# Reordering of the opening phase: first-pass loads, turning of the normalised x blocks, the relative-bias row, and sharing of the indexer-query copies between two engines

A Trainium2 kernel in raw Bass, reviewed for correctness before it was run.

## The reference

~~~python
import math
import jax, jax.numpy as jnp
from jax import lax
import numpy as np
D_MODEL = 1024
BATCH = 1
SEQ = 512
DEPTH = 1
CHUNK = 64
Q_BLOCK = 128
HEAD_DIM = 64
N_HEADS_SPARSE = 8
N_HEADS_SB = 8
W_SPARSE = N_HEADS_SPARSE * HEAD_DIM
W_SB = N_HEADS_SB * HEAD_DIM
N_IDX_HEADS = 8
IDX_DIM = 64
INDEX_TOPK = 256
N_BUCKETS = 32
MAX_DISTANCE = 128
D_FF = -(-8 * D_MODEL // (3 * 256)) * 256
RMS_EPS = 1e-6
IN_SIZES = (W_SPARSE, W_SPARSE, W_SPARSE,
            N_IDX_HEADS * IDX_DIM, IDX_DIM, N_IDX_HEADS,
            W_SB, W_SB, W_SB,
            D_MODEL, D_MODEL)
IN_WIDTH = sum(IN_SIZES)
kernel_name = 'hybrid_dsa_stickbreaking_block'
def rmsnorm(x, g):
    xf = x.astype(jnp.float32)
    y = xf * lax.rsqrt(jnp.mean(xf * xf, axis=-1, keepdims=True) + RMS_EPS) * g.astype(jnp.float32)
    return y.astype(x.dtype)
def split_columns(p):
    offs = np.cumsum(np.array(IN_SIZES))[:-1].tolist()
    return jnp.split(p, offs, axis=-1)
def t5_bucket(rel):
    nb = N_BUCKETS // 2
    max_exact = nb // 2
    ret = (rel > 0).astype(jnp.int32) * nb
    n = jnp.abs(rel)
    nf = jnp.maximum(n, 1).astype(jnp.float32)
    large = max_exact + (jnp.log(nf / max_exact) / math.log(MAX_DISTANCE / max_exact)
                         * (nb - max_exact)).astype(jnp.int32)
    large = jnp.minimum(large, nb - 1)
    return ret + jnp.where(n < max_exact, n, large)
def sparse_attention(q, k, v, q_idx, k_idx, w_idx, rel_bias):
    B, S, H, dh = q.shape
    top_k = min(INDEX_TOPK, S // 4)
    spos = jnp.arange(S)
    k_idx_f = k_idx.astype(jnp.float32)
    def block(blk):
        t0 = blk * Q_BLOCK
        tpos = t0 + jnp.arange(Q_BLOCK)
        qi = lax.dynamic_slice_in_dim(q_idx, t0, Q_BLOCK, axis=1).astype(jnp.float32)
        wi = lax.dynamic_slice_in_dim(w_idx, t0, Q_BLOCK, axis=1).astype(jnp.float32)
        dots = jax.nn.relu(jnp.einsum('bqhd,bsd->bqhs', qi, k_idx_f) * IDX_DIM ** -0.5)
        score = jnp.einsum('bqhs,bqh->bqs', dots, wi * N_IDX_HEADS ** -0.5)
        admissible = (spos[None, :] // CHUNK) <= (tpos[:, None] // CHUNK)
        score = jnp.where(admissible[None], score, -jnp.inf)
        top_val, top_idx = lax.top_k(score, top_k)
        valid = jnp.isfinite(top_val)
        k_sel = jax.vmap(lambda kb, ib: kb[ib])(k, top_idx).astype(jnp.float32)
        v_sel = jax.vmap(lambda vb, ib: vb[ib])(v, top_idx).astype(jnp.float32)
        qa = lax.dynamic_slice_in_dim(q, t0, Q_BLOCK, axis=1).astype(jnp.float32)
        logits = jnp.einsum('bqhd,bqkhd->bhqk', qa, k_sel) * dh ** -0.5
        rel = top_idx - tpos[None, :, None]
        bias = rel_bias.astype(jnp.float32)[t5_bucket(rel)]
        logits = logits + bias.transpose(0, 3, 1, 2)
        logits = jnp.where(valid[:, None], logits, -jnp.inf)
        p = jax.nn.softmax(logits, axis=-1)
        return jnp.einsum('bhqk,bqkhd->bqhd', p, v_sel).astype(q.dtype)
    o = lax.map(block, jnp.arange(S // Q_BLOCK))
    return o.transpose(1, 0, 2, 3, 4).reshape(B, S, H * dh)
def stick_breaking_attention(q, k, v):
    B, S, H, dh = q.shape
    spos = jnp.arange(S)
    kf = k.astype(jnp.float32)
    vf = v.astype(jnp.float32)
    def block(blk):
        t0 = blk * Q_BLOCK
        tpos = t0 + jnp.arange(Q_BLOCK)
        qb = lax.dynamic_slice_in_dim(q, t0, Q_BLOCK, axis=1).astype(jnp.float32)
        z = jnp.einsum('bqhd,bshd->bhqs', qb, kf) * dh ** -0.5
        causal = (spos[None, :] < tpos[:, None])[None, None]
        log_beta = jax.nn.log_sigmoid(z)
        log_keep = jnp.where(causal, log_beta - z, 0.0)
        between = lax.cumsum(log_keep, axis=3, reverse=True) - log_keep
        a = jnp.where(causal, jnp.exp(log_beta + between), 0.0)
        return jnp.einsum('bhqs,bshd->bqhd', a, vf).astype(q.dtype)
    o = lax.map(block, jnp.arange(S // Q_BLOCK))
    return o.transpose(1, 0, 2, 3, 4).reshape(B, S, H * dh)
def setup_inputs(seed: int = 0) -> dict:
    key = jax.random.key(seed)
    ks = jax.random.split(key, 16)
    f32 = jnp.float32
    def w(k, shape, fan_in):
        return jax.random.normal(k, shape, f32) * fan_in ** -0.5
    def gain(k):
        return 1.0 + 0.05 * jax.random.normal(k, (DEPTH, D_MODEL), f32)
    return {
        'x': jax.random.normal(ks[0], (BATCH, SEQ, D_MODEL), f32),
        'w_in': w(ks[1], (DEPTH, D_MODEL, IN_WIDTH), D_MODEL),
        'w_branch_sparse': w(ks[2], (DEPTH, W_SPARSE, D_MODEL), W_SPARSE),
        'w_branch_sb': w(ks[3], (DEPTH, W_SB, D_MODEL), W_SB),
        'w_out': w(ks[4], (DEPTH, D_MODEL, D_MODEL), D_MODEL),
        'w_gate_up': w(ks[5], (DEPTH, D_MODEL, 2 * D_FF), D_MODEL),
        'w_down': w(ks[6], (DEPTH, D_FF, D_MODEL), D_FF),
        'g_pre_mix': gain(ks[7]),
        'g_post_mix': gain(ks[8]),
        'g_pre_ffn': gain(ks[9]),
        'g_post_ffn': gain(ks[10]),
        'rel_bias': 0.5 * jax.random.normal(ks[11], (N_BUCKETS, N_HEADS_SPARSE), f32),
    }
def reference(x, w_in, w_branch_sparse, w_branch_sb, w_out, w_gate_up, w_down,
              g_pre_mix, g_post_mix, g_pre_ffn, g_post_ffn, rel_bias):
    B, S, _ = x.shape
    for l in range(DEPTH):
        h = rmsnorm(x, g_pre_mix[l])
        proj = h @ w_in[l]
        (qa, ka, va, qi, ki, wi, qb, kb, vb, gate_a, gate_b) = split_columns(proj)
        o_a = sparse_attention(
            qa.reshape(B, S, N_HEADS_SPARSE, HEAD_DIM),
            ka.reshape(B, S, N_HEADS_SPARSE, HEAD_DIM),
            va.reshape(B, S, N_HEADS_SPARSE, HEAD_DIM),
            qi.reshape(B, S, N_IDX_HEADS, IDX_DIM), ki, wi, rel_bias)
        o_b = stick_breaking_attention(
            qb.reshape(B, S, N_HEADS_SB, HEAD_DIM),
            kb.reshape(B, S, N_HEADS_SB, HEAD_DIM),
            vb.reshape(B, S, N_HEADS_SB, HEAD_DIM))
        m = (jax.nn.sigmoid(gate_a) * (o_a @ w_branch_sparse[l])
             + jax.nn.sigmoid(gate_b) * (o_b @ w_branch_sb[l]))
        x = x + rmsnorm(m @ w_out[l], g_post_mix[l])
        h = rmsnorm(x, g_pre_ffn[l])
        g, u = jnp.split(h @ w_gate_up[l], 2, axis=-1)
        x = x + rmsnorm((jax.nn.silu(g) * u) @ w_down[l], g_post_ffn[l])
    return x
_drawn_inputs = setup_inputs
def setup_inputs(seed=0):
    import zlib
    import numpy as np
    out = dict(_drawn_inputs(seed))
    spreads = {}
    factors = {}
    for name, (base, spread) in spreads.items():
        noise = np.random.default_rng([zlib.crc32(name.encode()), seed]).standard_normal(out[name].shape)
        drawn = base * np.exp(spread * noise) if base else spread * noise
        out[name] = __import__('jax').numpy.asarray(drawn.astype(out[name].dtype))
    for name, factor in factors.items():
        out[name] = (out[name] * factor).astype(out[name].dtype)
    return out
~~~

## The kernel before

This version passed the check below.

Parts that the change does not touch are left out, as marked.

~~~python
import math
from contextlib import ExitStack
import numpy as np
import concourse.bass as bass
from concourse import mybir
F32 = mybir.dt.float32
F32R = mybir.dt.float32r
ACT = mybir.ActivationFunctionType
ALU = mybir.AluOpType
P = 128
D, S = 1024, 512
KC = D // P
TB = S // P
HD = 64
HEADS = 8
PAIRS = HEADS // 2
CHUNK = 64
TOPK = min(256, S // 4)
FF = -(-8 * D // (3 * 256)) * 256
FC = FF // P
EPS = 1e-6
BUCKETS, MAX_DISTANCE = 32, 128
W = HEADS * HD
COL_QA, COL_KA, COL_VA, COL_QI = 0, W, 2 * W, 3 * W
COL_KI = 4 * W
COL_QB = COL_KI + HD + HEADS
COL_KB, COL_VB = COL_QB + W, COL_QB + 2 * W
COL_GA = COL_QB + 3 * W
COL_GB = COL_GA + D
KW = HD + HEADS
WARM = 9
RING = 4
T_QKB = 0
T_V = T_QKB + 2
T_FILL = T_V + KC
T_QKA = T_FILL + 6
T_GA = T_QKA + 2 * PAIRS
T_GB = T_GA + KC
T_BR = T_GB + KC
T_OUT = T_BR + KC
T_UP = T_OUT + KC
T_DOWN = T_UP + 2 * FC
T_END = T_DOWN + FC
PACK = {4: 0, 3: 512, 1: 896, 2: 1024}
TRI = 1280
ALL = 2 * HEADS
FILL = T_BR - T_FILL
GATES = T_GA - T_FILL
READ = PAIRS + 2
LAST = 4
REPLACED = -3.4e38
OUTSIDE = -3.0e38
MASKED = -1.0e30
FIRST_FILL = 16
STEPS = (5, 8, 1)
ROUNDS = TOPK // 8
FIRST_ROUNDS = 11
# ... lines 58 to 80 left out
def build(nc, first, gain_cols, first_kw, x, w_in, w_branch_sparse, w_branch_sb, w_out, w_gate_up, w_down,
          g_pre_mix, g_post_mix, g_pre_ffn, g_post_ffn, rel_bias, out):
    ctx = ExitStack()
    def sem(name):
        return ctx.enter_context(nc.semaphore(name))
# ... lines 86 to 173 left out
    ps = ctx.enter_context(nc.psum_tensor("ps", [P, 8, 512], F32))
    flat = ps[:, :, :].rearrange("p b n -> p (b n)")
    def bank(b, cols=512):
        return ps[:, b, 0:cols]
    Z = [2 * 512, 5 * 512]
# ... lines 179 to 184 left out
    f_dram = nc.dram_tensor("f_dram", (HEADS, 384), F32, kind="Internal").ap()
    f_copies = nc.dram_tensor("f_copies", (HEADS, P, 384), F32, kind="Internal").ap()
# ... lines 187 to 226 left out
    wbr = [w_branch_sparse[0].rearrange("(c p) n -> p c n", p=P),
           w_branch_sb[0].rearrange("(c p) n -> p c n", p=P)]
    block = ctx.enter_context(nc.Block())
    def at(i, n=1):
        return bass.ds(i, n)
    @block.sync
    def _(sp):
        def chunk_rows(c):
            if c >= RING:
                sp.wait_ge(xg_lo_done, c - RING + 1)
                sp.wait_ge(wq_lo_done, c - RING + 1)
            sp.dma_start(xf[:, c % RING, :], first[c, :, :]).then_inc(first_in[c], 16)
        sp.dma_start(xf[:, 0, 0:S], first[0, :, 0:S]).then_inc(first_in[0], 16)
        sp.dma_start(xf[:, 0, S:2 * S], first[0, :, S:2 * S]).then_inc(first_wq_in, 16)
        chunk_rows(1)
        sp.wait_ge(first_wq_in, 16)
        sp.dma_start(x_in[:, 0, :], x_rows[:, 0, :]).then_inc(x_in_got[0], 16)
        sp.dma_start(g_in[:, :], g_pre_mix[0:1, :].partition_broadcast(P)).then_inc(g_row_in, 16)
        sp.dma_start(rel_in_rows[:, :], rel_bias).then_inc(small_in, 16)
        for t in range(1, TB):
            chunk_rows(t + 1)
            sp.dma_start(x_in[:, t, :], x_rows[:, t, :]).then_inc(x_in_got[t], 16)
        for c in range(TB + 1, KC):
            chunk_rows(c)
        sp.dma_start(kw_raw[:, :, :].rearrange("p c n -> p (c n)"), first_kw).then_inc(kw_in, 16)
        def pair(d, j, src, first=None):
            if not isinstance(d, int) or d >= 2:
                sp.wait_ge(w_lo_done, (d - 1) * 2)
            if not isinstance(d, int) or d >= 1:
                sp.wait_ge(raw_in, d * 32)
            if first:
                first(d, j)
            for u in range(2):
                dst, s = src(raw[:, at((d % 2) * 2 + u), :], j, u)
                sp.dma_start(dst, s).then_inc(raw_in, 16)
        def cols(w, first, step_j, step_u):
            def src(dst, j, u):
                return dst.rearrange("p o (c n) -> p (o c) n", c=KC), w[:, :, at(first + j * step_j + u * step_u, P)]
            return src
# ... lines 266 to 275 left out
        loop(T_V, KC // 2, v_rows)
        sp.wait_ge(f_out, 1)
        sp.dma_start(f_dram, f_bias[:, :]).then_inc(f_out, 16)
        pair(T_FILL // 2, 1, heads_b)
        sp.wait_ge(f_out, 17)
        sp.dma_start(f_copies, f_dram.unsqueeze(1).to_broadcast([HEADS, P, 384])).then_inc(f_out, 16)
        def toeplitz_rows(j):
            if j >= 2:
                sp.wait_ge(bias_mask_done, j - 1)
            sp.dma_start(toeplitz[:, j % 2, :], bass.AP(
                f_copies.tensor, j * (P * 384) + (P - 1), [[383, P], [1, 2 * P]])).then_inc(toep_in[j % 2], 16)
        for j in (2, 3):
            pair(T_FILL // 2 + j - 1, j, heads_b)
        sp.wait_ge(f_out, 33)
        toeplitz_rows(0)
        toeplitz_rows(1)
# ... lines 292 to 318 left out
        sp.dma_start(g_mix_row[:, :], g_post_mix[0:1, :].partition_broadcast(P)).then_inc(g_mix_in, 16)
        sp.dma_start(x1[:, 0, :], x_rows[:, 0, :]).then_inc(x1_in[0], 16)
        sp.dma_start(g_ffn_row[:, :], g_pre_ffn[0:1, :].partition_broadcast(P)).then_inc(g_ffn_in, 16)
        sp.dma_start(x1[:, 1, :], x_rows[:, 1, :]).then_inc(x1_in[1], 16)
        pair(T_UP // 2, 0, cols(wup, 0, P, FF))
        for t in (2, 3):
            sp.dma_start(x1[:, t, :], x_rows[:, t, :]).then_inc(x1_in[t], 16)
        pair(T_UP // 2 + 1, 1, cols(wup, 0, P, FF))
        sp.dma_start(g_out_row[:, :], g_post_ffn[0:1, :].partition_broadcast(P)).then_inc(g_out_in, 16)
# ... lines 328 to 339 left out
    def _(pe):
        mm = nc.tensor.matmul
        def weights(t):
            pe.wait_ge(w_hi_done, t + 1)
            pe.wait_ge(w_lo_done, t + 1)
        def chunk_mms(acc, slot, c, first, last, a_hi_, a_lo_, hi=w_hi, lo=w_lo):
            whi_c = hi[:, slot, c * P:(c + 1) * P]
            wlo_c = lo[:, slot, c * P:(c + 1) * P]
# ... lines 348 to 354 left out
        def proj_blocks(i, t0, t1):
# ... lines 356 to 359 left out
            return ins
        def token_block(t, slot, act_hi_, act_lo_, first, last, hi=w_hi, lo=w_lo):
            for p, (a, w) in enumerate(((act_hi_, hi), (act_hi_, lo), (act_lo_, hi))):
                for n in range(2):
                    ins = mm(bank(2 * t + n), a[:, t * P:(t + 1) * P], w[:, slot, n * 512:(n + 1) * 512],
                             start=first and p == 0, stop=last and p == 2)
            return ins
        def token_tile(slot, act_hi_, act_lo_, first, last, order=range(TB), before=None, signal=None,
                       hi=w_hi, lo=w_lo):
            for i, t in enumerate(order):
# ... lines 370 to 375 left out
        def block_in_halves(t, hi, lo, acts):
            for n in range(2):
# ... lines 378 to 381 left out
                ins.then_inc(tile_done if n else block_done, 1)
        def block_by_block(end, hi, lo, acts, ready, before=None, lead=LAST, blocks=TB):
            steps = [(t, i) for part in ((0, lead), (lead, LAST)) for t in range(2) for i in range(*part)]
            for t, i in steps + [(t, i) for t in range(2, blocks) for i in range(LAST)]:
# ... lines 386 to 396 left out
            pe.wait_ge(x_normed, k * TB + t + 1)
            pe.wait_ge(x1_kept, t + 1)
            for c in range(KC):
                ins = nc.tensor.transpose(bank(2 * t + c // 4)[:, c % 4 * P:(c % 4 + 1) * P],
                                          src[:, t, c * P:(c + 1) * P], ident[:, :])
            ins.then_inc(block_turned, 1)
        def first_part(k, tile, u, t0, t1):
            if t0 == 0:
                weights(tile + u)
            pe.wait_ge(h_lo_done, k * TB + t1)
            ins = proj_blocks(u, t0, t1)
            if t1 == TB:
                ins.then_inc(tile_done, 1)
        def turn_x(t):
            pe.wait_ge(x_normed, t + 1)
            if t:
                pe.wait_ge(h_lo_done, t)
            for c in range(KC):
                ins = nc.tensor.transpose(bank(4 + c // 4)[:, c % 4 * P:(c % 4 + 1) * P],
                                          x_in[:, t, c * P:(c + 1) * P], ident[:, :])
            ins.then_inc(block_turned, 1)
        pe.wait_ge(warm_done, 1)
        for _ in range(WARM):
            mm(bank(4)[:, 0:P], warm[:, :], warm[:, :], start=True, stop=True)
        def first_pass(w, act, c, first, last):
            for j in range(PAIRS):
                ins = mm(bank(j), w[:, c, j * P:(j + 1) * P], act[:, c, :], start=first, stop=last)
            return ins
        for c in range(KC):
            pe.wait_ge(xg_hi_done, c + 1)
            pe.wait_ge(*((wq_hi_done, c) if c else (wq_hi0_done, 1)))
            first_pass(wq_hi, xg_hi, c, c == 0, False)
            pe.wait_ge(xg_lo_done, c + 1)
            first_pass(wq_hi, xg_lo, c, False, False)
            pe.wait_ge(wq_lo_done, c + 1)
            first_pass(wq_lo, xg_hi, c, False, c == KC - 1).then_inc(chunk_done, 1)
            if c == 2:
                pe.wait_ge(const, 1)
            if 2 <= c < 2 + TB:
                turn_x(c - 2)
            if c == 2 + TB:
                pe.wait_ge(small_in, 16)
                mm(ps[0:HEADS, 7, 0:BUCKETS], rel_in_rows[:, :], ident[0:BUCKETS, 0:BUCKETS],
                   start=True, stop=True).then_inc(small_turned, 1)
        pe.wait_ge(kw_hi_done, 1)
        pe.wait_ge(kw_lo_done, 1)
        pe.wait_ge(h_lo_done, TB)
        for c in range(KC):
            acc = ps[0:KW, 6, :]
            mm(acc, kw_hi[:, c, :], h_hi[:, c, :], start=c == 0, stop=False)
            mm(acc, kw_hi[:, c, :], h_lo[:, c, :], start=False, stop=False)
            ins = mm(acc, kw_lo[:, c, :], h_hi[:, c, :], start=False, stop=c == KC - 1)
        ins.then_inc(kw_done, 1)
        def indexer_scores(h):
            s = (h + 1) % 2
            if h >= 2:
                pe.wait_ge(idx_relu, h - 1)
            if h == 0:
# ... lines 455 to 475 left out
        pe.wait_ge(wi_t_done, 1)
        pe.wait_ge(small_kept, 1)
        for t in range(TB):
            ins = mm(ps[:, 7, t * HEADS:(t + 1) * HEADS], wi_t[HD:KW, t * P:(t + 1) * P],
# ... lines 480 to 586 left out
        for c in range(KC // 2):
            pe.wait_ge(m_lo_done, c + 1)
            weights(T_OUT + c)
            token_tile(c % 2, m_hi[:, c, :], m_lo[:, c, :], c == 0, False,
                       order=(0, 2, 1, 3) if c == 0 else range(TB),
                       before=out_banks if c == 0 else None).then_inc(tile_done, 1)
        def turn_finished(t, i):
            if t == TB - 1 and i in (0, 2):
# ... lines 595 to 603 left out
        def up(j):
            for u in range(2):
                for g in range(2):
                    weights(T_UP + 4 * j + 2 * u + g)
                    if g == 0:
                        pe.wait_ge(act_done, 2 * j + u + 1)
                    proj_part(bank(2 * u + g), g, 0, KC).then_inc(tile_done, 1)
        with pe.Fori(1, FC // 2) as j:
            up(j)
        def activations(c):
            pe.wait_ge(d_hi_done, c + 1)
            pe.wait_ge(d_lo_done, c + 1)
        def down(c, u, first, order=range(TB), before=None):
            weights(c + T_DOWN)
            activations(c)
# ... lines 619 to 633 left out
    def _(sc):
        run = nc.scalar.activation
        def split(d, u):
            sc.wait_ge(raw_in, d * 32 + 32)
            if not isinstance(d, int) or d >= 1:
                sc.wait_ge(tile_done, d * 2 + (u - 1))
            run(w_hi[:, at(u), :], raw[:, at((d % 2) * 2 + u), :], ACT.Copy).then_inc(w_hi_done, 1)
        def read_out(t, u, slot, scale):
            sc.wait_ge(tile_done, t + 1)
            run(proj[:, at(slot), :], ps[:, at(u), :], ACT.Copy, scale=scale).then_inc(acc_free, 1)
        def split_qk(i):
            g, h = i // 2, i % 2
            r = slice(HD * h, HD * h + HD)
            sc.wait_ge(acc_free, 2 * g + (PAIRS + 2))
            if i >= 2:
                sc.wait_ge(scores_done, i - 1)
            run(q_twice[r, h, :], proj[r, 2 * g, :], ACT.Copy).then_inc(qk_hi_done, 1)
            run(k_both[r, h, :], proj[r, 2 * g + 1, :], ACT.Copy).then_inc(qk_hi_done, 1)
            o = slice(HD - HD * h, P - HD * h)
            run(q_twice[o, h, :], proj[r, 2 * g, :], ACT.Copy).then_inc(qk_hi_done, 1)
        def split_v(g):
            if g == 0:
                sc.wait_ge(vb_kept, TB)
            else:
                sc.wait_ge(out_done, 2 * g)
            first = (g * P + W) % (2 * W)
            run(v_both[:, :, :, 0:HD], v_tok[:, :, first:first + P].rearrange("p t (h d) -> p h t d", h=2),
                ACT.Copy).then_inc(v_hi_done, 1)
        def square(k, t, src, dst):
            run(dst, src, ACT.Square, accum_out=sumsq[:, k * TB + t:k * TB + t + 1]).then_inc(squared[k], 1)
        def root(k, t):
            i = slice(k * TB + t, k * TB + t + 1)
            sc.wait_ge(var_done[k], t + 1)
            run(std[:, i], var[:, i], ACT.Sqrt).then_inc(root_done[k], 1)
        def block_banks(t):
            return flat[:, 2 * t * 512:(2 * t + 2) * 512].rearrange("p (c n) -> p c n", n=P)
        def round_turned(k, t):
            sc.wait_ge(block_turned, k * TB + t + 1)
            run(h_hi[:, :, t * P:(t + 1) * P], block_banks(t if k else 2), ACT.Copy).then_inc(h_hi_done, 1)
        def square_x(t):
            sc.wait_ge(x_in_got[t], 16)
            if t:
                sc.wait_ge(squared[0], t)
            square(0, t, x_in[:, t, :], x_square[:, :])
        def round_x(c):
            sc.wait_ge(first_in[c], 16)
            run(xg_hi[:, c, :], xf[:, c % RING, 0:S], ACT.Copy, scale=g_cols[:, c:c + 1]).then_inc(xg_hi_done, 1)
        def round_wq(c):
            run(wq_hi[:, c, :], xf[:, c % RING, S:2 * S], ACT.Copy).then_inc(wq_hi_done, 1)
        sc.dma_start(g_cols[:, :], gain_cols).then_inc(g_cols_in, 16)
        nc.scalar.preload_act_table(ACT.Sqrt)
        sc.sem_inc(acc_free, PAIRS)
        sc.wait_ge(g_cols_in, 16)
        round_x(0)
# ... lines 688 to 696 left out
        sc.wait_ge(kw_in, 16)
        run(kw_hi[:, :, :], kw_raw[:, :, :], ACT.Copy).then_inc(kw_hi_done, 1)
        split(T_QKB // 2, 0)
        split(T_QKB // 2, 1)
        def split_value(c):
            hi, _, slot = value_slot(c)
            sc.wait_ge(raw_in, (T_V + c) // 2 * 32 + 32)
            if c >= LAST:
                sc.wait_ge(tile_done, T_V + c - LAST + 1 - 2 if c < LAST + 2 else T_V + c - 1)
            run(hi[:, slot, :], raw[:, (T_V + c) % 4, :], ACT.Copy).then_inc(w_hi_done, 1)
        sc.wait_ge(xg_lo_done, KC)
        sc.wait_ge(wq_lo_done, KC)
        split_value(0)
        split_value(1)
        for t in range(PAIRS):
            if t == 2:
                sc.wait_ge(kw_done, 1)
                run(wi_t[HD:KW, :], ps[HD:KW, 6, :], ACT.Copy, scale=float(HEADS) ** -0.5).then_inc(wi_t_done, 1)
            sc.wait_ge(chunk_done, KC)
            for h in range(2):
                r, o = slice(HD * h, HD * h + HD), slice(HD - HD * h, P - HD * h)
                run(qi_twice[r, 2 * t + h, :], ps[r, t, :], ACT.Copy).then_inc(qi_hi_done, 1)
                run(qi_twice[o, 2 * t + h, :], ps[r, t, :], ACT.Copy).then_inc(qi_hi_done, 1)
        split_value(2)
        split_value(3)
        def keep_sb(j, u, first):
            read_out(first + u, u, j * 2 + u, HD ** -0.5 if u == 0 else 1.0)
        for h in range(HEADS):
            s = h % 2
            sc.wait_ge(idx_scores, h + 1)
            if h >= 2:
                sc.wait_ge(idx_summed, h - 1)
            run(relu_buf[:, s, 0:PACK[1]], z(1 - s, 0, PACK[1]), ACT.Relu, scale=HD ** -0.5)
            run(relu_buf[:, s, PACK[2]:TRI], z(1 - s, PACK[2], TRI), ACT.Relu, scale=HD ** -0.5).then_inc(idx_relu, 1)
            if h % 4 == 1:
                keep_sb(0, h // 4, T_QKB)
        split_qk(0)
        split_qk(1)
# ... lines 735 to 737 left out
        for t in range(TB):
            if t == TB - 1:
                split(T_FILL // 2, 1)
            sc.wait_ge(*((v_done, t + 1) if t < TB - 1 else (tile_done, T_V + KC)))
            run(v_tok[:, t, 0:W], bank(2 * t), ACT.Copy).then_inc(va_kept, 1)
            run(v_tok[:, t, W:2 * W], bank(2 * t + 1), ACT.Copy).then_inc(vb_kept, 1)
        split_v(0)
        nc.scalar.preload_act_table(ACT.Sigmoid)
        def split_fill(k):
            hi, _, slot = fill_slot(k)
            sc.wait_ge(raw_in, (T_FILL + k) // 2 * 32 + 32)
            sc.wait_ge(tile_done, T_FILL + k - 2)
            run(hi[:, slot, :], raw[:, (T_FILL + k) % 4, :], ACT.Copy).then_inc(w_hi_done, 1)
        def tile_end(k):
            sc.wait_ge(tile_done, T_FILL + k + 1)
# ... lines 753 to 787 left out
        def turned_hi(i):
            sc.wait_ge(probs_turned, i + 1)
            run(a_hi[:, :], z(1, 0, TRI), ACT.Copy).then_inc(a_hi_done, 1)
        def att_rest_of(i):
            sc.wait_ge(out_done, i + 1)
            if i:
                sc.wait_ge(att_out_done, i)
            run(att_rest[:, :], ps[HD:P, 5, :], ACT.Copy).then_inc(att_rest_done, 1)
        def out_hi(i):
            r, chunk = slice(HD * (i % 2), HD * (i % 2) + HD), (i // 2 + PAIRS) % KC
            sc.wait_ge(att_out_done, i + 1)
            run(o_hi[r, chunk, :], att_out[r, :], ACT.Copy).then_inc(o_hi_done, 1)
        def gate(slot):
            sc.wait_ge(acc_free, READ + GATES + slot + 1)
# ... lines 802 to 884 left out
        def round_act(c, u):
            sc.wait_ge(act_done, c + 3)
            run(d_hi[:, at(u), :], act[:, at(c), :], ACT.Copy).then_inc(d_hi_done, 1)
        def up(j):
            for u in range(2):
                split(j * 2 + (T_UP // 2 + u + 1), 0)
                sc.wait_ge(act_done, j * 2 + (u + 1))
                run(silu[:, u, :], bank(2 * u), ACT.Silu).then_inc(silu_done, 1)
                split(j * 2 + (T_UP // 2 + u + 1), 1)
        sc.wait_ge(raw_in, T_UP // 2 * 32 + 96)
        for u in range(2):
            sc.wait_ge(tile_done, T_UP + u + 1)
            run(w_hi[:, u, :], raw[:, (T_UP + u) % 4, :], ACT.Copy).then_inc(w_hi_done, 1)
            if u == 0:
                run(silu[:, 0, :], bank(0), ACT.Silu).then_inc(silu_done, 1)
        sc.wait_ge(tile_done, T_UP + 3)
        run(silu[:, 1, :], bank(2), ACT.Silu).then_inc(silu_done, 1)
        with sc.Fori(1, FC // 2 - 1) as j:
            up(j)
# ... lines 904 to 911 left out
        for i in range(LAST):
            c = FC - LAST + i
            sc.wait_ge(raw_in, (T_DOWN + c) // 2 * 32 + 32)
            run(wd_hi[:, i, :], raw[:, (T_DOWN + c) % 4, :], ACT.Copy).then_inc(w_hi_done, 1)
            run(h_hi[:, i, :], act[:, c, :], ACT.Copy).then_inc(d_hi_done, 1)
        nc.scalar.preload_act_table(ACT.Sqrt)
        for t in range(TB - 1):
            square_sum(3, t, T_END, TB - 1)
            root(3, t)
        for n in range(2):
# ... lines 922 to 925 left out
            k = 4 * TB - 1 + n
            run(silu[:, n, :], bank(2 * TB - 2 + n), ACT.Square, accum_out=sumsq[:, k:k + 1]).then_inc(squared[3], 1)
        root(3, TB - 1)
    @block.gpsimd
    def _(gp):
        sub = ALU.subtract
        nc.gpsimd.memset(ident[:, :], 0.0).then_inc(const_gp, 1)
        gp.wait_ge(const_gp, 1)
        nc.gpsimd.affine_select(ident[:, :], ident[:, :], pattern=[[-1, P]], base=0, channel_multiplier=1,
                                compare_op=ALU.not_equal, fill=1.0).then_inc(const, 1)
        def split(d, u):
            gp.wait_ge(w_hi_done, d * 2 + (u + 1))
            nc.gpsimd.tensor_tensor(w_lo[:, at(u), :], raw[:, at((d % 2) * 2 + u), :], w_hi[:, at(u), :], sub).then_inc(w_lo_done, 1)
        def split_qk(i, tiles):
            g, h = i // 2, i % 2
# ... lines 941 to 943 left out
            gp.wait_ge(qk_hi_done, 3 * i + 1)
            nc.gpsimd.tensor_tensor(q_lo[r, h, :], proj[r, 2 * g, :], q_twice[r, h, :], sub).then_inc(q_lo_done, 1)
            gp.wait_ge(q_lo_done, i + 3)
        def split_v(g):
            gp.wait_ge(v_hi_done, g + 1)
            first = (g * P + W) % (2 * W)
            nc.gpsimd.tensor_tensor(v_both[:, :, :, HD:P], v_tok[:, :, first:first + P].rearrange("p t (h d) -> p h t d", h=2),
                                    v_both[:, :, :, 0:HD], sub).then_inc(v_lo_done, 1)
        def rest_out(i):
            r, chunk = slice(HD * (i % 2), HD * (i % 2) + HD), (i // 2 + PAIRS) % KC
            gp.wait_ge(o_hi_done, i + 1)
            nc.gpsimd.tensor_tensor(o_lo[r, chunk, :], att_out[r, :], o_hi[r, chunk, :], sub).then_inc(o_lo_done, 1)
            gp.wait_ge(o_lo_done, i + 1)
        def bias_and_mask(j):
# ... lines 958 to 969 left out
        def rest_wq(c):
            gp.wait_ge(*((wq_hi_done, c) if c else (wq_hi0_done, 1)))
            nc.gpsimd.tensor_tensor(wq_lo[:, c, :], xf[:, c % RING, S:2 * S], wq_hi[:, c, :], sub).then_inc(wq_lo_done, 1)
        for c in range(KC):
            rest_wq(c)
            if c == KC - 1:
                gp.wait_ge(h_hi_done, TB)
                gp.wait_ge(wq_lo_done, KC)
                nc.gpsimd.memset(zeros8[:, :], 0.0).then_inc(const_gp, 1)
                gp.wait_ge(const_gp, 2)
            if c == 4:
                gp.wait_ge(wq_lo_done, c + 1)
                for h in range(2):
                    if h:
                        gp.wait_ge(qi_lo_zeroed, h)
                    nc.gpsimd.memset(qi_lo[HD - HD * h:P - HD * h, h::2, :].bitcast(F32), 0.0).then_inc(qi_lo_zeroed, 1)
                gp.wait_ge(qi_lo_zeroed, 2)
        split(T_QKB // 2, 0)
        split(T_QKB // 2, 1)
        def split_value(c):
            hi, lo, slot = value_slot(c)
            gp.wait_ge(w_hi_done, T_V + c + 1)
            nc.gpsimd.tensor_tensor(lo[:, slot, :], raw[:, (T_V + c) % 4, :], hi[:, slot, :], sub).then_inc(w_lo_done, 1)
        gp.wait_ge(small_kept, 1)
        for b, first, last in bias_runs():
            ins = nc.gpsimd.tensor_scalar(f_bias[:, first:last], zeros8[:, first:last], rel_t[:, b:b + 1], None, ALU.add)
        ins.then_inc(f_out, 1)
        gp.wait_ge(chunk_done, KC)
        nc.gpsimd.memset(ends[:, :], 0.0).then_inc(ends_done, 1)
        split_value(0)
        split_value(1)
        gp.wait_ge(ends_done, 1)
        for b in range(TB):
            own = PACK[b + 1] + b * P
            ins = nc.gpsimd.affine_select(ends[:, own:own + P], ends[:, own:own + P], pattern=[[-1, P]], base=0,
                                          channel_multiplier=1, compare_op=ALU.not_equal, fill=1.0)
        ins.then_inc(ends_done, 1)
        gp.wait_ge(idx_summed, HEADS)
        gp.wait_ge(ends_done, 2)
        gp.wait_ge(w_lo_done, T_V + 2)
        for h in range(2):
            if h:
                gp.wait_ge(q_lo_done, h)
            nc.gpsimd.memset(q_lo[HD - HD * h:P - HD * h, h, :].bitcast(F32), 0.0).then_inc(q_lo_done, 1)
        gp.wait_ge(q_lo_done, 2)
        split_qk(0, T_V + 2)
        split_qk(1, T_V + 2)
        for c in range(2, KC):
            split_value(c)
        split(T_FILL // 2, 0)
        split(T_FILL // 2, 1)
        split_v(0)
        def split_fill(k):
            hi, lo, slot = fill_slot(k)
            gp.wait_ge(w_hi_done, T_FILL + k + 1)
            nc.gpsimd.tensor_tensor(lo[:, slot, :], raw[:, (T_FILL + k) % 4, :], hi[:, slot, :], sub).then_inc(w_lo_done, 1)
        def tiles(first, end):
            for k in tiles_ended(first, end):
                if k + 3 < FILL + 2:
                    split_fill(k + 3)
        def tiles_before(end):
            return T_FILL + min(FILL + 2, 3 + len(tiles_ended(0, end)))
        split_fill(2)
# ... lines 1033 to 1057 left out
        for c in range(KC // 2, KC):
            gp.wait_ge(w_hi_done, T_OUT + c + 1)
            nc.gpsimd.tensor_tensor(wo_lo[:, c - KC // 2, :], raw[:, (T_OUT + c) % 4, :], wo_hi[:, c - KC // 2, :],
                                    sub).then_inc(w_lo_done, 1)
        split(T_UP // 2, 0)
        split(T_UP // 2, 1)
        for u in range(2):
            gp.wait_ge(w_hi_done, T_UP + u + 3)
            nc.gpsimd.tensor_tensor(wu_lo[:, u, :], raw[:, (T_UP + 2 + u) % 4, :], wu_hi[:, u, :], sub).then_inc(w_lo_done, 1)
        with gp.Fori(T_UP // 2 + 2, (T_END - LAST) // 2) as d:
            for u in range(2):
                split(d, u)
        gp.wait_ge(d_lo_done, 4 * LAST)
        for i in range(LAST):
            t = T_END - LAST + i
            gp.wait_ge(w_hi_done, t + 1)
            nc.gpsimd.tensor_tensor(wd_lo[:, i, :], raw[:, t % 4, :], wd_hi[:, i, :], sub).then_inc(w_lo_done, 1)
        for t in range(2):
            gp.wait_ge(y_normed, TB + t + 1)
            nc.gpsimd.tensor_tensor(x1[:, t, :], x1[:, t, :], y_buf[:, t, :], ALU.add).then_inc(y_done[0], 1)
    @block.vector
    def _(ve):
        stt, tt, ts = nc.vector.scalar_tensor_tensor, nc.vector.tensor_tensor, nc.vector.tensor_scalar
        sub = ALU.subtract
        def variance(k, t):
            i = slice(k * TB + t, k * TB + t + 1)
            ve.wait_ge(squared[k], t + 1)
            ts(var[:, i], sumsq[:, i], 1.0 / D, EPS, ALU.mult, ALU.add).then_inc(var_done[k], 1)
        def inverse(k, t):
            i = slice(k * TB + t, k * TB + t + 1)
            ve.wait_ge(root_done[k], t + 1)
            nc.vector.reciprocal(rstd[:, i], std[:, i]).then_inc(inverse_done[k], 1)
            ve.wait_ge(inverse_done[k], t + 1)
        def scale_rows(k, t, dst, src, gain):
            inverse(k, t)
            stt(dst, src, rstd[:, k * TB + t:k * TB + t + 1], gain, ALU.mult, ALU.mult).then_inc(x_normed, 1)
        def rest_turned(k, t):
            ve.wait_ge(h_hi_done, k * TB + t + 1)
            b = 2 * t if k else 4
            tt(h_lo[:, :, t * P:(t + 1) * P], flat[:, b * 512:(b + 2) * 512].rearrange("p (c n) -> p c n", n=P),
               h_hi[:, :, t * P:(t + 1) * P], sub).then_inc(h_lo_done, 1)
        nc.vector.memset(warm[:, :], 0.0).then_inc(warm_done, 1)
        ve.sem_inc(act_done, 2)
        def rest_x(c):
            ve.wait_ge(xg_hi_done, c + 1)
            stt(xg_lo[:, c, :], xf[:, c % RING, 0:S], g_cols[:, c:c + 1], xg_hi[:, c, :], ALU.mult, sub).then_inc(xg_lo_done, 1)
        def norm_x(t):
            if t == 0:
                ve.wait_ge(gain_spread, 1)
            scale_rows(0, t, x_in[:, t, :], x_in[:, t, :], flat[:, 6 * 512:8 * 512])
        ve.wait_ge(first_wq_in, 16)
        nc.vector.tensor_copy(wq_hi[:, 0, :], xf[:, 0, S:2 * S]).then_inc(wq_hi0_done, 1)
        rest_x(0)
        rest_x(1)
        ve.wait_ge(g_row_in, 16)
        nc.vector.tensor_copy(flat[:, 6 * 512:8 * 512], g_in[:, :]).then_inc(gain_spread, 1)
        for c in range(2, KC):
            if c < 2 + TB:
                variance(0, c - 2)
            rest_x(c)
            if c < 2 + TB:
                norm_x(c - 2)
            if c >= TB:
                rest_turned(0, c - TB)
        ve.wait_ge(kw_hi_done, 1)
        tt(kw_lo[:, :, :], kw_raw[:, :, :], kw_hi[:, :, :], sub).then_inc(kw_lo_done, 1)
        ve.wait_ge(small_turned, 1)
        far = t5_bucket(-MAX_DISTANCE - 1)
        nc.vector.tensor_copy(rel_far[:, :], ps[0:HEADS, 7, far:far + 1]).then_inc(far_kept, 1)
        ve.wait_ge(far_kept, 1)
        ts(rel_t[:, :], ps[0:HEADS, 7, 0:BUCKETS], rel_far[:, 0:1], None, sub).then_inc(small_kept, 1)
        for t in range(PAIRS):
            if t == 2:
                ve.wait_ge(kw_done, 1)
                nc.vector.tensor_copy(ki_hi[0:HD, :], ps[0:HD, 6, :]).then_inc(ki_hi_done, 1)
                nc.vector.tensor_copy(ki_both[0:HD, :], ps[0:HD, 6, :]).then_inc(ki_halves_done, 1)
                nc.vector.tensor_copy(ki_hi[HD:P, :], ps[0:HD, 6, :]).then_inc(ki_halves_done, 1)
                ve.wait_ge(ki_hi_done, 1)
                tt(ki_both[HD:P, :], ps[0:HD, 6, :], ki_hi[0:HD, :], sub).then_inc(ki_halves_done, 1)
            if t == PAIRS - 1:
                ve.wait_ge(wi_done, 1)
                for b in range(TB):
                    ins = ts(w_tok[:, b, :], ps[:, 7, b * HEADS:(b + 1) * HEADS], rstd[:, b:b + 1], None, ALU.mult)
                ins.then_inc(w_tok_done, 1)
            ve.wait_ge(qi_hi_done, 4 * t + 4)
            ve.wait_ge(qi_lo_zeroed, 2)
            for h in range(2):
                r = slice(HD * h, HD * h + HD)
                ins = tt(qi_lo[r, 2 * t + h, :], ps[r, t, :], qi_twice[r, 2 * t + h, :], sub)
            ins.then_inc(qi_rest_done, 1)
        ve.wait_ge(w_tok_done, 1)
        for h in range(HEADS):
            ve.wait_ge(idx_relu, h + 1)
            for b in (3, 2, 1):
                a, n = PACK[b + 1], (b + 1) * P
                src, w = relu_buf[:, h % 2, a:a + n], w_tok[:, b, h:h + 1]
                if h == 0:
                    ins = ts(score[:, a:a + n], src, w, None, ALU.mult)
                else:
                    if b == 3:
                        ve.wait_ge(idx_summed, h)
                    ins = stt(score[:, a:a + n], src, w, score[:, a:a + n], ALU.mult, ALU.add)
            ins.then_inc(idx_summed, 1)
        def k_rest(i):
            g, h = i // 2, i % 2
            r, o = slice(HD * h, HD * h + HD), slice(HD - HD * h, P - HD * h)
            ve.wait_ge(qk_hi_done, 3 * i + 2)
            tt(k_both[o, h, :], proj[r, 2 * g + 1, :], k_both[r, h, :], sub).then_inc(k_lo_done, 1)
        ve.wait_ge(idx_summed, HEADS)
        for b in (3, 2, 1):
            a = PACK[b + 1] + b * P + CHUNK
            nc.vector.memset(score[0:CHUNK, a:a + CHUNK], OUTSIDE).then_inc(round_replaced, 1)
        def best_eight(r):
            ve.wait_ge(round_replaced, r * 3 + 3)
            for i, b in enumerate((3, 2, 1)):
                a = PACK[b + 1]
                nc.vector.max(max8[:, i, :], score[:, a:a + (b + 1) * P]).then_inc(round_max, 1)
            ve.wait_ge(round_max, r * 3 + 3)
            for i, b in enumerate((3, 2, 1)):
# ... lines 1177 to 1180 left out
        def mask_the_rest():
            ve.wait_ge(round_replaced, 3 * (ROUNDS + 1))
            for a, n in ((0, PACK[1]), (PACK[2], 2 * P)):
                ts(score[:, a:a + n], score[:, a:a + n], (REPLACED + OUTSIDE) / 2, MASKED, ALU.is_gt, ALU.mult)
            nc.vector.memset(score[:, PACK[1]:PACK[1] + P], 0.0).then_inc(round_replaced, 1)
            ve.wait_ge(round_replaced, 3 * (ROUNDS + 1) + 1)
            nc.vector.memset(score[0:CHUNK, PACK[1] + CHUNK:PACK[1] + P], MASKED).then_inc(mask_done, 1)
            for b in (3, 2):
                a, n = PACK[b + 1], (b - 1) * P
# ... lines 1190 to 1204 left out
        def logits_and_max(i):
# ... lines 1206 to 1216 left out
            ve.wait_ge(logits_done, j + 1)
            ts(neg_max[:, h, :], row_max[:, h, :], -1.0, None, ALU.mult).then_inc(neg_max_done, 1)
        def normalise(i):
            j, h = i - HEADS, i % 2
            ve.wait_ge(exp_done, j + 1)
            nc.vector.reciprocal(p_inv[:, h, :], p_sum[:, h, :]).then_inc(p_inv_done, 1)
            ve.wait_ge(p_inv_done, j + 1)
            for b in (3, 2, 0, 1):
# ... lines 1225 to 1227 left out
        def turned_lo(i):
            ve.wait_ge(a_hi_done, i + 1)
            tt(a_lo[:, :], z(1, 0, TRI), a_hi[:, :], sub).then_inc(a_lo_done, 1)
        def sum_out(i):
            r = slice(HD * (i % 2), HD * (i % 2) + HD)
            ve.wait_ge(att_rest_done, i + 1)
            if 2 <= i:
                ve.wait_ge(o_lo_done, i - 1)
            tt(att_out[r, :], ps[0:HD, 5, :], att_rest[:, :], ALU.add).then_inc(att_out_done, 1)
        def rest_out(i):
            r, chunk = slice(HD * (i % 2), HD * (i % 2) + HD), (i // 2 + PAIRS) % KC
            ve.wait_ge(o_hi_done, i + 1)
            ve.wait_ge(o_lo_done, i)
            tt(o_lo[r, chunk, :], att_out[r, :], o_hi[r, chunk, :], sub).then_inc(o_lo_done, 1)
        for b in range(TB):
            last = PACK[b + 1] + (b + 1) * P - 1
# ... lines 1244 to 1362 left out
_INS = ["x", "w_in", "w_branch_sparse", "w_branch_sb", "w_out", "w_gate_up", "w_down",
        "g_pre_mix", "g_post_mix", "g_pre_ffn", "g_post_ffn", "rel_bias"]
def kernel(**inputs):
# ... lines 1366 to 1373 left out
    for name, a in laid.items():
        arrays[f"in_{name}"] = np.ascontiguousarray(a)
        args.append(nc.dram_tensor(f"in_{name}", a.shape, F32, kind="ExternalInput").ap())
    for name in _INS:
        a = np.ascontiguousarray(inputs[name])
        arrays[f"in_{name}"] = a
        args.append(nc.dram_tensor(f"in_{name}", a.shape, mybir.dt.from_np(a.dtype), kind="ExternalInput").ap())
    args.append(nc.dram_tensor("out", (1, S, D), F32, kind="ExternalOutput").ap())
# ... lines 1382 to 1384 left out
~~~

## The change

The change shortens the opening of the kernel. Chunk loads are queued one step earlier and the tiny bias load goes behind them. The x blocks are transposed one chunk later, and the last block goes to banks 6 and 7, which the gain row has just vacated, so it need not wait for banks 4 and 5. The bias-row transpose moves to bank 5, and GpSimd builds `f_bias` only after the value splits that PE needs sooner. One of the four indexer-query copies per pair moves from ScalarE to VectorE, whose remainders now wait only for the halves they read.

~~~diff
--- before.py
+++ after.py
@@ -238,17 +238,17 @@
             sp.dma_start(xf[:, c % RING, :], first[c, :, :]).then_inc(first_in[c], 16)
         sp.dma_start(xf[:, 0, 0:S], first[0, :, 0:S]).then_inc(first_in[0], 16)
         sp.dma_start(xf[:, 0, S:2 * S], first[0, :, S:2 * S]).then_inc(first_wq_in, 16)
         chunk_rows(1)
-        sp.wait_ge(first_wq_in, 16)
+        chunk_rows(2)
         sp.dma_start(x_in[:, 0, :], x_rows[:, 0, :]).then_inc(x_in_got[0], 16)
         sp.dma_start(g_in[:, :], g_pre_mix[0:1, :].partition_broadcast(P)).then_inc(g_row_in, 16)
+        for t in range(1, TB):
+            chunk_rows(t + 2)
+            sp.dma_start(x_in[:, t, :], x_rows[:, t, :]).then_inc(x_in_got[t], 16)
+        for c in range(TB + 2, KC):
+            chunk_rows(c)
         sp.dma_start(rel_in_rows[:, :], rel_bias).then_inc(small_in, 16)
-        for t in range(1, TB):
-            chunk_rows(t + 1)
-            sp.dma_start(x_in[:, t, :], x_rows[:, t, :]).then_inc(x_in_got[t], 16)
-        for c in range(TB + 1, KC):
-            chunk_rows(c)
         sp.dma_start(kw_raw[:, :, :].rearrange("p c n -> p (c n)"), first_kw).then_inc(kw_in, 16)
         def pair(d, j, src, first=None):
             if not isinstance(d, int) or d >= 2:
                 sp.wait_ge(w_lo_done, (d - 1) * 2)
@@ -408,12 +408,13 @@
             if t1 == TB:
                 ins.then_inc(tile_done, 1)
         def turn_x(t):
             pe.wait_ge(x_normed, t + 1)
-            if t:
+            if 1 <= t < TB - 1:
                 pe.wait_ge(h_lo_done, t)
+            first = 6 if t == TB - 1 else 4
             for c in range(KC):
-                ins = nc.tensor.transpose(bank(4 + c // 4)[:, c % 4 * P:(c % 4 + 1) * P],
+                ins = nc.tensor.transpose(bank(first + c // 4)[:, c % 4 * P:(c % 4 + 1) * P],
                                           x_in[:, t, c * P:(c + 1) * P], ident[:, :])
             ins.then_inc(block_turned, 1)
         pe.wait_ge(warm_done, 1)
         for _ in range(WARM):
@@ -431,13 +432,14 @@
             pe.wait_ge(wq_lo_done, c + 1)
             first_pass(wq_lo, xg_hi, c, False, c == KC - 1).then_inc(chunk_done, 1)
             if c == 2:
                 pe.wait_ge(const, 1)
-            if 2 <= c < 2 + TB:
-                turn_x(c - 2)
-            if c == 2 + TB:
+            if 3 <= c < 3 + TB:
+                turn_x(c - 3)
+            if c == KC - 1:
+                pe.wait_ge(h_lo_done, TB - 1)
                 pe.wait_ge(small_in, 16)
-                mm(ps[0:HEADS, 7, 0:BUCKETS], rel_in_rows[:, :], ident[0:BUCKETS, 0:BUCKETS],
+                mm(ps[0:HEADS, 5, 0:BUCKETS], rel_in_rows[:, :], ident[0:BUCKETS, 0:BUCKETS],
                    start=True, stop=True).then_inc(small_turned, 1)
         pe.wait_ge(kw_hi_done, 1)
         pe.wait_ge(kw_lo_done, 1)
         pe.wait_ge(h_lo_done, TB)
@@ -668,9 +670,9 @@
         def block_banks(t):
             return flat[:, 2 * t * 512:(2 * t + 2) * 512].rearrange("p (c n) -> p c n", n=P)
         def round_turned(k, t):
             sc.wait_ge(block_turned, k * TB + t + 1)
-            run(h_hi[:, :, t * P:(t + 1) * P], block_banks(t if k else 2), ACT.Copy).then_inc(h_hi_done, 1)
+            run(h_hi[:, :, t * P:(t + 1) * P], block_banks(t if k or t == TB - 1 else 2), ACT.Copy).then_inc(h_hi_done, 1)
         def square_x(t):
             sc.wait_ge(x_in_got[t], 16)
             if t:
                 sc.wait_ge(squared[0], t)
@@ -715,9 +717,10 @@
             sc.wait_ge(chunk_done, KC)
             for h in range(2):
                 r, o = slice(HD * h, HD * h + HD), slice(HD - HD * h, P - HD * h)
                 run(qi_twice[r, 2 * t + h, :], ps[r, t, :], ACT.Copy).then_inc(qi_hi_done, 1)
-                run(qi_twice[o, 2 * t + h, :], ps[r, t, :], ACT.Copy).then_inc(qi_hi_done, 1)
+                if h == 0:
+                    run(qi_twice[o, 2 * t + h, :], ps[r, t, :], ACT.Copy).then_inc(qi_hi_done, 1)
         split_value(2)
         split_value(3)
         def keep_sb(j, u, first):
             read_out(first + u, u, j * 2 + u, HD ** -0.5 if u == 0 else 1.0)
@@ -989,12 +992,8 @@
         def split_value(c):
             hi, lo, slot = value_slot(c)
             gp.wait_ge(w_hi_done, T_V + c + 1)
             nc.gpsimd.tensor_tensor(lo[:, slot, :], raw[:, (T_V + c) % 4, :], hi[:, slot, :], sub).then_inc(w_lo_done, 1)
-        gp.wait_ge(small_kept, 1)
-        for b, first, last in bias_runs():
-            ins = nc.gpsimd.tensor_scalar(f_bias[:, first:last], zeros8[:, first:last], rel_t[:, b:b + 1], None, ALU.add)
-        ins.then_inc(f_out, 1)
         gp.wait_ge(chunk_done, KC)
         nc.gpsimd.memset(ends[:, :], 0.0).then_inc(ends_done, 1)
         split_value(0)
         split_value(1)
@@ -1013,9 +1012,16 @@
             nc.gpsimd.memset(q_lo[HD - HD * h:P - HD * h, h, :].bitcast(F32), 0.0).then_inc(q_lo_done, 1)
         gp.wait_ge(q_lo_done, 2)
         split_qk(0, T_V + 2)
         split_qk(1, T_V + 2)
-        for c in range(2, KC):
+        for c in range(2, LAST + 2):
+            split_value(c)
+        gp.wait_ge(small_kept, 1)
+        gp.wait_ge(const_gp, 2)
+        for b, first, last in bias_runs():
+            ins = nc.gpsimd.tensor_scalar(f_bias[:, first:last], zeros8[:, first:last], rel_t[:, b:b + 1], None, ALU.add)
+        ins.then_inc(f_out, 1)
+        for c in range(LAST + 2, KC):
             split_value(c)
         split(T_FILL // 2, 0)
         split(T_FILL // 2, 1)
         split_v(0)
@@ -1092,9 +1098,9 @@
             inverse(k, t)
             stt(dst, src, rstd[:, k * TB + t:k * TB + t + 1], gain, ALU.mult, ALU.mult).then_inc(x_normed, 1)
         def rest_turned(k, t):
             ve.wait_ge(h_hi_done, k * TB + t + 1)
-            b = 2 * t if k else 4
+            b = 2 * t if k or t == TB - 1 else 4
             tt(h_lo[:, :, t * P:(t + 1) * P], flat[:, b * 512:(b + 2) * 512].rearrange("p (c n) -> p c n", n=P),
                h_hi[:, :, t * P:(t + 1) * P], sub).then_inc(h_lo_done, 1)
         nc.vector.memset(warm[:, :], 0.0).then_inc(warm_done, 1)
         ve.sem_inc(act_done, 2)
@@ -1122,11 +1128,11 @@
         ve.wait_ge(kw_hi_done, 1)
         tt(kw_lo[:, :, :], kw_raw[:, :, :], kw_hi[:, :, :], sub).then_inc(kw_lo_done, 1)
         ve.wait_ge(small_turned, 1)
         far = t5_bucket(-MAX_DISTANCE - 1)
-        nc.vector.tensor_copy(rel_far[:, :], ps[0:HEADS, 7, far:far + 1]).then_inc(far_kept, 1)
+        nc.vector.tensor_copy(rel_far[:, :], ps[0:HEADS, 5, far:far + 1]).then_inc(far_kept, 1)
         ve.wait_ge(far_kept, 1)
-        ts(rel_t[:, :], ps[0:HEADS, 7, 0:BUCKETS], rel_far[:, 0:1], None, sub).then_inc(small_kept, 1)
+        ts(rel_t[:, :], ps[0:HEADS, 5, 0:BUCKETS], rel_far[:, 0:1], None, sub).then_inc(small_kept, 1)
         for t in range(PAIRS):
             if t == 2:
                 ve.wait_ge(kw_done, 1)
                 nc.vector.tensor_copy(ki_hi[0:HD, :], ps[0:HD, 6, :]).then_inc(ki_hi_done, 1)
@@ -1138,12 +1144,14 @@
                 ve.wait_ge(wi_done, 1)
                 for b in range(TB):
                     ins = ts(w_tok[:, b, :], ps[:, 7, b * HEADS:(b + 1) * HEADS], rstd[:, b:b + 1], None, ALU.mult)
                 ins.then_inc(w_tok_done, 1)
-            ve.wait_ge(qi_hi_done, 4 * t + 4)
+            ve.wait_ge(chunk_done, KC)
+            nc.vector.tensor_copy(qi_twice[0:HD, 2 * t + 1, :], ps[HD:P, t, :])
             ve.wait_ge(qi_lo_zeroed, 2)
             for h in range(2):
                 r = slice(HD * h, HD * h + HD)
+                ve.wait_ge(qi_hi_done, 3 * t + (3 if h else 1))
                 ins = tt(qi_lo[r, 2 * t + h, :], ps[r, t, :], qi_twice[r, 2 * t + h, :], sub)
             ins.then_inc(qi_rest_done, 1)
         ve.wait_ge(w_tok_done, 1)
         for h in range(HEADS):
~~~

## The check

The check is the build for the chip, then a run in the instruction-level simulator with its race detector on. The run must end, and the outputs must be finite and agree with the reference within bounds. The ways it can end:

A. it passes
B. a data race: two accesses to the same memory (SBUF, PSUM or DRAM) that nothing orders, a PSUM bank conflict among them
C. a semaphore race: a wait that different increments can meet, or an increment or clear that is not ordered with a wait and can change what the wait sees
D. deadlock or hang: instructions wait on each other for ever, whether the build finds the cycle, the simulator stops, or the run times out
E. NaN or inf turns up in an output or on the way
F. wrong values: finite, but they differ from the reference by more than the check allows
G. a read of memory that was never written or still holds another tile's data, or an access out of bounds
H. the build refuses the kernel: no space, an operand or instruction that the hardware rules do not allow, or a check of the builder such as low-precision accumulation
I. the chip stops the program with an error

## The review, before the run

**Least trusted: banks 0–3 in the indexer-query section.** After `ve.wait_ge(chunk_done, KC)`, VectorE copies `ps[HD:P, t, :]` while ScalarE, released by the same count, reads both halves of bank t. VectorE's h=0 subtraction starts at `qi_hi_done` 3t+1. ScalarE may then still be in its second read of `ps[0:HD, t, :]`.
- Formerly `4 * t + 4` put every ScalarE read of bank t first. Now two reads of one bank and quadrant are unordered.
- No data hazard follows, since both only read.
- The Trainium skill's PSUM page says ScalarE and VectorE reads of one bank and quadrant collide on silicon. If the detector counts read against read, this fails as B.
- The earlier version's overlap in bank 6 does not settle it: `ps[HD:KW, 6, :]` and `ps[0:HD, 6, :]` are different quadrants.

**qi counts.** ScalarE now gives three increments per t: low half (3t+1), its duplicate (3t+2), high half (3t+3). The h=0 subtraction needs the first and h=1 the third, and both waits match. `qi_rest_done` still follows all ScalarE reads of bank t. It also follows VectorE's unsignalled copy, because the engine is in order; the existing h=0 `tt` relies on the same. The total falls from 16 to 12, so a PE wait above 12 in the omitted part of `indexer_scores` would hang. `qi_rest_done` makes such a wait unnecessary.

**Banks 4–7.**
- `turn_x(3)` writes banks 6 and 7 after `x_normed` 4, so `norm_x(3)` has finished reading the gain there.
- `round_turned` uses `block_banks(3)` and `rest_turned` uses b=6, so they agree.
- Blocks 1 and 2 still wait for `h_lo_done` 1 and 2.
- The bias transpose writes bank 5 after `h_lo_done` 3, when block 2 has been read.
- The `kw` accumulation waits for `h_lo_done` 4 before bank 6. The `wi` products in bank 7 come later in PE order.
- Indexer head 0 covers banks 5–7. PE has already passed `small_kept`, so bank 5 has been read.

**Progress of the opening loop.** Turns follow chunks 3, 4, 5 and 6. VectorE does `rest_turned(0, t)` after `rest_x(t+4)`, while `turn_x(t)` needs no `rest_x` later than `rest_x(t+3)`. The bias transpose follows chunk 7 and needs `rest_turned(0, 2)`, which VectorE reaches at c=6. No cycle appears. ScalarE's omitted loop must round chunk t+3 before `round_turned(0, t)`; VectorE's order suggests that it does.

**Sync queue.** Chunks 4 to 7 wait for `xg_lo_done` and `wq_lo_done` 1 to 4. `x_in[3]` sits behind chunk 5, which needs count 2; that precedes any use of block 3. Dropping SP's `first_wq_in` wait is safe: VectorE waits for it, and slot 0 is rewritten only after `wq_lo_done` 1, which follows.

**f_bias.** SP waits for `f_out` 1 after queuing value pair d=4, which needs `w_lo_done` 6. GpSimd reaches 8 after `split_value(5)`, then builds `f_bias`, so there is no cycle. Splits 4 and 5 need `tile_done` 1 and 2 and `raw_in` 128, none of which depends on `f_out`. The added `const_gp` wait is already satisfied.

**Aliases.** `zeros8` and `rel_t` must live longer, past the indexer phase. `ends` is now cleared without the `small_kept` wait, and the bias transpose is no longer covered by `chunk_done`. The allocation lines are not shown. Overlap with `score`, or of `ends` with `kw_raw`, would be a race. Overlap of `zeros8` with `v_tok` would be safe: `v_tok` is written after PE has used splits 6 and 7, which follow `f_bias`.

**Numerics.** The moved copy still rounds PSUM into `qi_twice`, as VectorE already does for `ki_hi`. The partition shift is likewise already in use there.

The visible counts and data orders close. What remains open is read against read in PSUM, and the unseen layout.

A 0.51, B 0.31, C 0.02, D 0.07, E 0.01, F 0.04, G 0.02, H 0.01, I 0.01

Forecast: A.

## The result

The version failed with a data race.

~~~text
PsumBankConflict: PSUM bank conflict (core 0): DVE READ(ps) and the earlier Activation READ(ps) both use PSUM bank 0, partitions 64-95, and nothing orders them: the earlier instruction is Activation instruction #36 and engine DVE is only synchronized with Activation instructions through #29. Two engines may not access one 2048-byte PSUM bank within the same 32-partition quadrant at the same time, reads included and whether or not their bytes overlap (here partitions 64-127 on Activation and 64-127 on DVE): the bank is one single-ported RAM per partition and the hardware does not arbitrate. On trn2 the NEFF runs to completion and NRT reports TRAINIUM_NC_ERROR_TYPE_PSUM_COLLISION (NRT_EXEC_COMPLETED_WITH_ERR, code 1004), a colliding read can return corrupted data and a colliding Activation or DVE write is mostly dropped; measured for every pairing of a PE write, an Activation read or write and a DVE read or write in one block, clean across quadrants and across banks. Order the two with a semaphore wait, or put them on different banks. (neuron-cc's scheduler fences such pairs, in a pass concourse does not run; Tile serializes the accesses to each PSUM bank.)
Prior Instruction I-3533 : ACT Activation out=[dt.float32r@qi_twice_88_set+262656:[[4096, 64], [1, 512]]] in=[dt.float32@ps_set+262144:[[4096, 64], [1, 512]], 0, 1, 0] func=ActivationFunctionType.Copy  update:S[qi_hi_done]++1
Current Instruction I-4993 : DVE TensorCopy wait:S[chunk_done]>=8 out=[dt.float32r@qi_twice_88_set+512:[[4096, 64], [1, 512]]] in=[dt.float32@ps_set+262144:[[4096, 64], [1, 512]]] 
~~~

## The repair

A later version passed the same check. Against the failing version:

~~~diff
--- before.py
+++ after.py
@@ -1139,24 +1139,23 @@
                 nc.vector.tensor_copy(ki_both[0:HD, :], ps[0:HD, 6, :]).then_inc(ki_halves_done, 1)
                 nc.vector.tensor_copy(ki_hi[HD:P, :], ps[0:HD, 6, :]).then_inc(ki_halves_done, 1)
                 ve.wait_ge(ki_hi_done, 1)
                 tt(ki_both[HD:P, :], ps[0:HD, 6, :], ki_hi[0:HD, :], sub).then_inc(ki_halves_done, 1)
             if t == PAIRS - 1:
                 ve.wait_ge(wi_done, 1)
                 for b in range(TB):
                     ins = ts(w_tok[:, b, :], ps[:, 7, b * HEADS:(b + 1) * HEADS], rstd[:, b:b + 1], None, ALU.mult)
                 ins.then_inc(w_tok_done, 1)
-            ve.wait_ge(chunk_done, KC)
+            ve.wait_ge(qi_hi_done, 3 * t + 3)
             nc.vector.tensor_copy(qi_twice[0:HD, 2 * t + 1, :], ps[HD:P, t, :])
             ve.wait_ge(qi_lo_zeroed, 2)
             for h in range(2):
                 r = slice(HD * h, HD * h + HD)
-                ve.wait_ge(qi_hi_done, 3 * t + (3 if h else 1))
                 ins = tt(qi_lo[r, 2 * t + h, :], ps[r, t, :], qi_twice[r, 2 * t + h, :], sub)
             ins.then_inc(qi_rest_done, 1)
         ve.wait_ge(w_tok_done, 1)
         for h in range(HEADS):
             ve.wait_ge(idx_relu, h + 1)
             for b in (3, 2, 1):
                 a, n = PACK[b + 1], (b + 1) * P
                 src, w = relu_buf[:, h % 2, a:a + n], w_tok[:, b, h:h + 1]
                 if h == 0:
~~~

## Which parts matter

Each of these was run through the same check:

- only the part of the repair at lines 1148 to 1148 (from `ve.wait_ge(chunk_done, KC)`) of the failing version: passed the check
- only the part of the repair at lines 1153 to 1153 (from `ve.wait_ge(qi_hi_done, 3 * t + (3 if h else 1))`) of the failing version: read memory that it had not written, or went out of bounds ("RuntimeError: Attempt to read data for sbuf tensor qi_twice_88 (id: 45) accessed memory that's uninitialized")

## Why

**The faulting pair.** The change lets VectorE make the low-half duplicate of the second head:

`ve.wait_ge(chunk_done, KC)`
`nc.vector.tensor_copy(qi_twice[0:HD, 2 * t + 1, :], ps[HD:P, t, :])`

ScalarE's reads of the same bank start behind `sc.wait_ge(chunk_done, KC)`. Both engines are therefore released by PE's eighth increment. Nothing orders VectorE's copy after ScalarE's reads, and before those reads ScalarE waits for no increment that VectorE makes at or after this copy.

**Decoding the message.** One partition of `ps` is 8 × 512 = 4096 elements.
- Both inputs start at 262144 = 64 × 4096, which is partition 64, bank 0, hence t = 0.
- The VectorE output offset of 512 is partition 0, row 1, which is `qi_twice[0:HD, 2 * t + 1, :]`.
- The ScalarE output offset is 262656 = 64 × 4096 + 512, which is partition 64, row 1. That is `run(qi_twice[r, 2 * t + h, :], ps[r, t, :], ACT.Copy)` with h = 1, ScalarE's third read of bank 0.

Both instructions read partitions 64–127 of bank 0. The checker refuses unordered access by two engines to one bank and quadrant, "reads included".

**The numbers 29 and 36.** VectorE's last preceding wait on an increment made by a ScalarE activation, in the printed code, is `ve.wait_ge(kw_hi_done, 1)`. After the `kw_hi` activation ScalarE runs two `split` copies, two `split_value` copies and then its three bank-0 reads. The third read is seven activations later, which fits #29 and #36.

**Before the change.** `ve.wait_ge(qi_hi_done, 4 * t + 4)` placed all four ScalarE reads of bank t ahead of any VectorE read of it. The new waits 3t+1 and 3t+3 stand after the copy, so they cannot order it. They match the data that the subtractions read from `qi_twice`; 3t+3 also puts ScalarE's reads of bank t ahead of the h = 1 subtraction. The wait 3t+1 also leaves the h = 0 subtraction unordered against ScalarE's second read of `ps[0:HD, t, :]`. No run shows that second pair reported.

**The repair.** Replacing the `chunk_done` wait by `ve.wait_ge(qi_hi_done, 3 * t + 3)` is what matters; alone it passed. ScalarE makes three increments per t, each on a read of bank t. The count 3t+3 therefore means that all of its reads of that bank have completed. VectorE runs in order, so the copy and both subtractions follow. It implies `chunk_done`, because ScalarE waited for that first. This is a real ordering and so a cure: it gives up the overlap on one bank and hides nothing from the checker.

Deleting the inner wait is clean-up. With the outer wait in place it is already satisfied. Deleted alone, it left VectorE with no wait on ScalarE's writes to `qi_twice`, and that run stopped on an uninitialised read of `qi_twice_88`.

The bank moves for `turn_x` and the bias transpose, the queue order and the later `f_bias` are in the version that passed with line 1148 alone. They have no part in this fault.

**Not settled.** The run of the deletion alone still contained the unordered copy, yet reported the unwritten read. Its message does not name the reading instruction, and why it came first is not shown. No timing is shown either.

## On a chip

Yes, it can do harm: the Trainium skill's page "PSUM — Partial Sum Buffer" reports that simultaneous ScalarE and VectorE reads of one bank and quadrant on trn2 raise `PSUM_COLLISION`, end with status 1004 and mostly return wrong data. The tool message names the same error and says that a colliding read can return corrupted data, but no chip run of this kernel is shown, and harm needs the two reads to overlap in time.

## The review in hindsight

The review named the cause but chose A. Its first item says that VectorE copies `ps[HD:P, t, :]` "while ScalarE, released by the same count, reads both halves of bank t", and that "two reads of one bank and quadrant are unordered".

The step that went wrong is "No data hazard follows, since both only read", followed by "If the detector counts read against read, this fails as B." That treated a stated rule as an open question. The same item had already cited the skill's statement that such reads collide, so the missing order was enough to forecast B.

The code gave a further sign. VectorE's subtractions needed only ScalarE's first and third copies of each t, yet the old wait was `4 * t + 4`. The fourth increment belongs to a duplicate that VectorE does not read, so for the data that VectorE itself reads `4 * t + 3` would have done; PE's waits for the duplicates are in lines left out. The old wait thus also kept ScalarE's last read of the bank ahead of VectorE.

The review saw that bank 6 is shared across different quadrants and rightly said that this does not settle the matter. Its counts of 3t+1 to 3t+3 were right, and the repair builds on 3t+3. The other places it cleared stayed unchanged in the version that passed.

## What to carry to other kernels

When work on a PSUM bank moves from one engine to another, list every access to that bank per 32-partition quadrant, reads included, and find the semaphore that orders each pair of accesses from different engines. Two engines released by the same producer count are not ordered against each other by that count. Before lowering or moving a wait, ask what else it ordered: a count larger than the data needs may be holding two engines apart on a bank. Check also that it precedes the first access and not only the first dependent value.
